# A change to a kernel

A Trainium2 kernel in Tile. Each change is traced through the code before it is run; then its result is given, and at the end why.

## The inputs

From the reference program:

~~~python
D_MODEL = 1024
BATCH = 1
SEQ = 512
DEPTH = 2
GRID_W = 64
CTX_LEN = 256
EPS = 1e-6
N_MIXERS = 4
D_MIX = D_MODEL
D_GROUP = D_MIX // N_MIXERS
A_HEADS = 4
A_DH = D_GROUP // A_HEADS
B_HEADS = 4
B_DH = D_GROUP // B_HEADS
WIN_H = 8
WIN_W = 16
C_HEADS = 4
C_DV = D_GROUP // C_HEADS
C_DK = C_DV // 2
C_GATE_RANK = 16
C_GATE_NORM = 16.0
D_HEADS = 4
D_NOPE = D_GROUP // D_HEADS
D_V = D_GROUP // D_HEADS
D_ROPE = D_NOPE // 2
ROPE_FREQS = D_ROPE // 4
ROPE_BASE = 10000.0
D_Q_RANK = 3 * D_GROUP // 4
D_KV_RANK = D_GROUP // 2
MLA_SCALE = (D_NOPE + D_ROPE) ** -0.5
Q_BLOCK = 128
CHUNK = 64
N_GROUPS = 4
EXPERTS_PER_GROUP = 8
N_EXPERTS = N_GROUPS * EXPERTS_PER_GROUP
TOP_K = 2
D_EXPERT = D_MODEL // 4
MOE_BLOCK = 256
IN_SIZES = (
    D_GROUP, D_GROUP, D_GROUP, D_GROUP, D_GROUP,
    D_GROUP, D_GROUP, D_GROUP,
    C_HEADS * C_DK, C_HEADS * C_DK, C_HEADS * C_DV, C_HEADS * C_DV,
    C_GATE_RANK, C_GATE_RANK,
    D_Q_RANK, D_KV_RANK, D_ROPE,
)
~~~

The reference program's inputs, by name, type and shape:

~~~text
x: float32 [1, 512, 1024]
c: float32 [1, 1024]
ctx: float32 [1, 256, 1024]
c_ctx: float32 [1024]
w_mod: float32 [2, 1024, 6144]
b_mod: float32 [2, 6144]
norm1_g: float32 [2, 1024]
norm2_g: float32 [2, 1024]
w_in: float32 [2, 1024, 3200]
w_out: float32 [2, 1024, 1024]
hgrn_lb_logits: float32 [2, 2, 256]
hgrn_norm_g: float32 [2, 256]
na_rpb: float32 [2, 4, 15, 31]
gla_wg_f: float32 [2, 16, 128]
gla_bg_f: float32 [2, 128]
gla_wg_b: float32 [2, 16, 128]
gla_bg_b: float32 [2, 128]
gla_norm_g: float32 [2, 256]
mla_q_norm_g: float32 [2, 192]
mla_w_uq: float32 [2, 192, 384]
mla_kv_norm_g: float32 [2, 128]
mla_w_ukv: float32 [2, 128, 512]
moe_w_rg: float32 [2, 1024, 4]
moe_b_rg: float32 [2, 4]
moe_w_re: float32 [2, 1024, 32]
moe_b_re: float32 [2, 32]
moe_w_gu: float32 [2, 32, 1024, 512]
moe_w_dn: float32 [2, 32, 256, 1024]
final_norm_g: float32 [1024]
~~~

## The kernel

This version passes the check below. Parts that the changes do not touch are left out, as marked.

~~~python
import math
from contextlib import ExitStack
import numpy as np
import concourse.bass as bass
import concourse.tile as tile
from concourse import mybir
from concourse._compat import with_exitstack
F32 = mybir.dt.float32
F32R = mybir.dt.float32r
BF16 = mybir.dt.bfloat16
I32 = mybir.dt.int32
AF = mybir.ActivationFunctionType
ALU = mybir.AluOpType
AX = mybir.AxisListType
P = 128
D = 1024
KT = 8
NT = 6
T = 768
CTXN = 256
DEPTH = 2
EPS = 1e-6
NEXP = 32
OOB = 1 << 20
C_H, C_NA, C_G, C_M = 0, 1280, 2048, 2848
# ... lines 26 to 32 stand in the diff
    cst = {}
    j = np.arange(P)[:, None]
    i = np.arange(P)[None, :]
    ident = (j == i).astype(f)
# ... lines 37 to 40 left out
    cst["masks"] = np.concatenate([ident, m_up, m_lo, half, ustrict], axis=1)
# ... lines 42 to 45 left out
    C = np.zeros((32, 512), f)
    S = np.zeros((32, 512), f)
    for d in range(32):
        a, part, q = d // 16, (d % 16) // 8, d % 8
        C[d] = co[:, a, q]
        S[d] = si[:, a, q] * (f(-1) if part == 0 else f(1))
    cst["rope"] = np.stack([C, S], axis=0)
    win = np.full((P, 4, 3, 16), -1e30, f)
    for tq in range(4):
        for m3 in range(3):
# ... lines 56 to 59 left out
            cs = np.clip(cq - 8, 0, 48)
# ... lines 61 to 71 left out
def hybrid_kernel(ctx: ExitStack, tc: tile.TileContext, a: dict, out: bass.AP, dbg=None, stop=None):
    nc = tc.nc
    V, S, G, TE = nc.vector, nc.scalar, nc.gpsimd, nc.tensor
    def dump(name, ap, dst=None):
        if dbg is not None and name in dbg:
# ... lines 77 to 82 left out
    class Pools(ExitStack):
        def pool(self, name, side="left", bufs=1):
            return self.enter_context(tc.tile_pool(name=name, bufs=bufs, side=side, reuse_waits="tile"))
        def close(self):
            if self in stacks:
                stacks.remove(self)
            if rings and rings[-1][0] is self:
                rings.pop()
            super().close()
    def pools():
        p = Pools()
        stacks.append(p)
# ... lines 95 to 98 left out
        for st_ in reversed(list(stacks)):
            st_.close()
        return True
    base = ctx.enter_context(ExitStack())
# ... lines 103 to 113 stand in the diff
            cur["pools"].close()
        cur["name"], cur["pools"] = name, pools()
# ... lines 116 to 139 stand in the diff
    def open_ring(n):
        p_ = pools()
        rings.append((p_, p_.pool("ring", side="right"), n))
        return p_
    def ring(shape, dtype=F32):
        _, p_, n_ = rings[-1]
        return p_.tile(shape, dtype, name="w", tag="w", bufs=n_)
# ... lines 147 to 152 left out
    ident, m_up, m_lo, halves, ustr = (masks[:, n, :] for n in range(5))
# ... lines 154 to 168 left out
    G.iota(iota_i, pattern=[[1, 64]], base=0, channel_multiplier=0)
# ... lines 170 to 172 left out
    G.iota(row1_i, pattern=[[2 * P, NT], [1, 2]], base=1, channel_multiplier=2)
# ... lines 174 to 195 left out
    pt = ppt()
# ... lines 197 to 203 left out
    V.tensor_tensor(lbt, lbt, bc(lbm, 0, 2), op=ALU.subtract)
# ... lines 205 to 207 left out
    V.tensor_tensor(lbt, lbt, bc(lbm, 0, 2), op=ALU.mult)
# ... lines 209 to 218 left out
    V.tensor_tensor(llb, llb, lz, op=ALU.add)
    llb_d = cp.tile([P, 4], F32, name="llb_d")
    V.tensor_tensor(llb_d, llb[:, 1], llb[:, 0], op=ALU.subtract)
    def mm(o, lhsT, rhs, start, stop, **kw):
        TE.matmul(o, lhsT, rhs, start=start, stop=stop, **kw)
    def rstd_of(dst, ss, n):
        S.activation(dst, ss, AF.Ln, bias=eps[0:dst.shape[0]], scale=1.0 / n)
        S.activation(dst, dst, AF.Exp, scale=-0.5)
    def rstd_col(ss, n):
        G.tensor_scalar(ss, ss, 1.0 / n, EPS, op0=ALU.mult, op1=ALU.add)
        G.tensor_tensor(ss, ss, mhalf, op=ALU.pow)
    def col_load(dst, vec, n, eng=None):
        with nc.allow_non_contiguous_dma(reason="small"):
            (eng or nc.sync).dma_start(dst, vec.rearrange("(k p) -> p k", k=n))
    def row_bcast(dst, vec):
        n = vec.shape[-1]
# ... lines 235 to 238 left out
    for t_ in bmt:
        V.memset(t_, 0.0)
    def modulation(L, gs):
        for g in gs:
            cs = slice(g * 512, (g + 1) * 512)
# ... lines 244 to 250 stand in the diff
                    nc.sync.dma_start(wt, a["w_mod"][L, k * P:(k + 4) * P, cs].rearrange("(k p) c -> p k c", p=P))
                for j in range(4):
                    mm(pm[32 * j:32 * j + 32, 0:P], cT[:, k, :], wt[:, k % 4, j * P:(j + 1) * P], k == 0, k == KT - 1)
# ... lines 254 to 262 stand in the diff
                for w in range(2):
                    V.scalar_tensor_tensor(ABs[L][:, w, 1], ABs[L][:, w, 1], 1.0, g1, op0=ALU.add, op1=ALU.mult)
            if g in (8, 9):
# ... lines 266 to 270 left out
                V.scalar_tensor_tensor(mr, mr, 1.0, g2, op0=ALU.add, op1=ALU.mult)
            if g >= 4:
                for w in range(2):
                    nc.sync.dma_start(MOD[L][w, cs].rearrange("(j c) -> j c", j=4),
                                      mr.rearrange("(j r) c -> j r c", r=32)[:, w, :])
            yield
    def mod_bcast(wk, L, v, w, tag):
        t = wk.tile([P, D], F32, name=tag, tag=tag, bufs=1)
        row_bcast(t, MOD[L][w, v * D:(v + 1) * D])
        return t
    def layer(L):
        last = L == DEPTH - 1
        qt0 = 2 if last else 0
        N = NT - qt0
# ... lines 285 to 295 left out
        class Env:
            safe = False
            def __init__(self, ni, ns):
                self.ni, self.ns = ni, ns
            def i(self, shape=(P, T), dtype=F32):
                return self.wi.tile(list(shape), dtype, name="i", tag="i", bufs=self.ni)
            def s(self, shape=(P, T), dtype=F32):
                return self.ws.tile(list(shape), dtype, name="s", tag="s", bufs=self.ns)
            def small(self, shape, nm, bufs=2, dtype=F32):
                return (self.ws or self.wi).tile(list(shape), dtype, name=nm, tag=nm, bufs=bufs)
        class Units(Env):
            nm = "u"
            def i(self, shape=(P, T), dtype=F32):
                return self.wi.tile(list(shape), dtype, name=self.nm, tag="u", bufs=self.ni)
            s = i
# ... lines 311 to 314 left out
        def weave(*gens):
            st_ = [[g_, 0, n_] for g_, n_ in gens]
            while st_:
                s_ = min(st_, key=lambda e_: e_[1] / e_[2])
                try:
                    next(s_[0])
                    s_[1] += 1
                except StopIteration:
                    st_.remove(s_)
        def take(g_, n_):
            for _ in range(n_):
                try:
                    next(g_)
                except StopIteration:
                    return
                yield
        def chain(*gens):
            for g_ in gens:
                yield from g_
        def norm1(E, halloc, from_y):
            n1 = pools()
            wk = n1.pool("n1p")
            AB = ABs[L]
# ... lines 338 to 354 left out
            for w in (1, 0):
                t0, cnt = TOKS[w]
                ts_ = slice(t0, t0 + cnt)
                for k in range(KT):
                    pt = ppt()
                    for n in range(cnt // P):
                        TE.transpose(pt[:, n * P:(n + 1) * P], xn[t0 // P + n][:, k * P:(k + 1) * P], ident)
                    sc, bi = AB[:, w, 1, k:k + 1], AB[:, w, 0, k:k + 1]
# ... lines 363 to 387 left out
        def fm(E, wt, c0, M, evac, groups=(0, 1)):
# ... lines 389 to 417 left out
        def safe_att(E, hpp, dk, q, k, d, cc, qsc, gsc, att):
            for li, s in enumerate((64, 32, 16, 8, 4, 2, 1, 0)):
# ... lines 420 to 435 left out
                for h in range(hpp):
                    sl = slice(h * dk, h * dk + dk)
                    for n in qtiles:
                        pa = pmm()
                        ts_ = slice(n * P, (n + 1) * P)
# ... lines 441 to 444 left out
        def recurrence(E, npt, hpp, dk, q_of, kg_of, v_of, qsc, gsc, blk, levels, gate_of, gcol, orow, safe, flag):
# ... lines 446 to 448 left out
            def prepare(q2, d):
# ... lines 450 to 458 left out
                dec = E.small([P, NT], "dec", 3)
                if shared:
                    mid = v3(cc, P)[:, :, P // 2 - 1 if d == 0 else P // 2]
                    un = E.small([P, NT], "un")
                    V.tensor_tensor(un, end, mid, op=ALU.subtract)
                    if d == 0:
                        V.tensor_tensor(dec[:, 0:5], un[:, 0:5], mid[:, 1:6], op=ALU.add)
                    else:
                        V.tensor_tensor(dec[:, 3:6], un[:, 2:5], mid[:, 3:6], op=ALU.add)
                        V.tensor_tensor(dec[:, 0:1], un[:, 5:6], mid[:, 0:1], op=ALU.add)
                        V.tensor_tensor(dec[:, 1:2], un[:, 0:1], mid[:, 1:2], op=ALU.add)
                    for sl in ((slice(0, 5),) if d == 0 else (slice(0, 2), slice(3, 6))):
                        S.activation(dec[:, sl], dec[:, sl], AF.Exp, scale=gsc)
                else:
                    e0, e1 = E.s(), E.s()
                    dd = e1 if d == 0 else e0
                    V.tensor_tensor(v3(dd, P), at_of(c, P, P - 1), v3(cc, P), op=ALU.subtract)
                    S.activation(e0, c if d == 0 else dd, AF.Exp, scale=gsc)
# ... lines 477 to 483 stand in the diff
                    if safe:
                        for t_ in atts[q2]:
                            V.memset(t_, 0.0)
                if safe:
                    safe_att(E, hpp, dk, q, k, d, cc, qsc, gsc, atts[q2])
                else:
# ... lines 490 to 492 left out
                    if shared:
                        e1, e0 = kb
                q0s[q2, d] = e0
                sts[q2, d] = (e1, dec)
            def states(q2, d):
                e1, dec = sts[q2, d]
                order = [0, 1, 2, 3, 4, 5] if d == 0 else [1, 0, 5, 4, 3, 2]
                kT = E.s((P, NT, P))
                for n0, n1 in tgroups(0, 4):
                    pt = ppt()
                    for n in range(n0, n1):
                        TE.transpose(pt[:, (n - n0) * P:(n - n0 + 1) * P], e1[:, n * P:(n + 1) * P], ident)
# ... lines 505 to 512 left out
                for a_, n in enumerate(order[:-1]):
                    nx = order[a_ + 1]
# ... lines 515 to 533 left out
            def outputs(q2):
                for f in range(W // P):
                    gate = gate_of(q2 * (W // P) + f)
                    full = None
                    for n0, n1 in tgroups(qt0, 4):
                        m = n1 - n0
                        po = ppt()
                        for n in range(n0, n1):
# ... lines 542 to 546 left out
                            for d in range(2):
                                if (d == 0 and n == 0) or (d == 1 and n == 1):
                                    continue
                                for hh in range(2):
                                    h = 2 * f + hh
                                    sl = slice(h * dk, h * dk + dk)
# ... lines 553 to 559 left out
                        ts_ = slice(n0 * P, n1 * P)
# ... lines 561 to 575 left out
        def within(E, hpp, dk, q, k, d, cc, qsc, gsc, att, blk, levels, flag, kb):
# ... lines 577 to 579 left out
            for li, s in enumerate(levels):
                half = [slice(0, s), slice(s, 2 * s)]
# ... lines 582 to 584 left out
                for dst, sg, hs, c_, src in ((lk, ksg, kp, 1.0, k), (lq, -ksg, qp, qsc, q)):
                    o_ = v3(dst[:, li], s)
                    V.tensor_tensor(o_, v3(cc, 2 * s)[:, :, hs], ref, op=ALU.subtract)
                    S.activation(o_, o_, AF.Exp, scale=sg)
                    V.scalar_tensor_tensor(o_, o_, c_, v3(src, 2 * s)[:, :, hs], op0=ALU.mult, op1=ALU.mult)
            yield
            bk, bq = E.s(), E.s()
            V.tensor_tensor(v3(bq, blk), v3(cc, blk), at_of(cc, blk, blk // 2 - 1 if d == 0 else blk // 2), op=ALU.subtract)
            ends = bass.AP(tensor=bq.tensor, offset=bq.offset, ap=[list(bq.ap[0]), [blk, T // blk], [blk - 1, 2]])
            V.tensor_reduce(flag, ends, axis=AX.XY, op=ALU.max, apply_absolute_value=True)
            if gsc != 1.0:
                G.tensor_scalar(flag, flag, gsc, None, op0=ALU.mult)
# ... lines 597 to 603 stand in the diff
            for h in range(hpp):
                sl = slice(h * dk, h * dk + dk)
                for n0, n1 in tgroups(qt0, 4):
                    pa = pmm().rearrange("p (a b) -> p a b", b=P)
                    for n in range(n0, n1):
                        t0 = n * P
                        u = n - n0
                        mm(pa[:, u, :], bk[sl, t0:t0 + P], bq[sl, t0:t0 + P], True, True, skip_group_check=True)
                        for li, s in enumerate(levels):
                            for b0 in range(0, P, 2 * s):
                                bs = slice((t0 + b0) // 2, (t0 + b0) // 2 + s)
                                lo, hi = slice(b0, b0 + s), slice(b0 + s, b0 + 2 * s)
                                jj, ii = (lo, hi) if d == 0 else (hi, lo)
                                mm(pa[jj, u, ii], lk[sl, li, bs], lq[sl, li, bs], True, True, skip_group_check=True)
# ... lines 618 to 620 left out
                    else:
                        tb = E.s((P, 4, P))
                        V.tensor_tensor(tb[:, 0:m], pa[:, 0:m], bc(m_lo, 0, m), op=ALU.mult)
                        G.tensor_tensor(att[h][:, n0:n1], att[h][:, n0:n1], tb[:, 0:m], op=ALU.add)
                    yield
        lo0 = qt0 * P
        def silus(E, c0, pieces, spill=None):
            u = [E.i(), E.i()]
            pieces.extend(u)
            wt = wchunk(E, [(c0, 256)])
            for q2 in range(2):
                if last:
                    V.memset(u[q2][:, 0:lo0], 0.0)
                t_ = E.i()
                def ev(p, t0, cnt, w, q2=q2, t_=t_):
                    S.copy(u[q2][:, t0:t0 + cnt], p)
                    V.tensor_scalar_max(t_[:, t0:t0 + cnt], p, -87.0)
                yield from fm(E, wt, q2 * P, P, ev, qgroups)
                ts_ = slice(lo0, T)
                S.activation(t_[:, ts_], t_[:, ts_], AF.Exp, scale=-1.0)
                S.activation(t_[:, ts_], t_[:, ts_], AF.Ln, bias=1.0)
                S.activation(t_[:, ts_], t_[:, ts_], AF.Exp, scale=-1.0)
                G.tensor_tensor(u[q2][:, ts_], u[q2][:, ts_], t_[:, ts_], op=ALU.mult)
                if spill is not None:
                    nc.sync.dma_start(GD[spill + q2][:, lo0:T], u[q2][:, lo0:T])
                yield
# ... lines 647 to 723 left out
        def na_project(E, nq, nk, nv):
            wt = wchunk(E, [(C_NA + 512, 256)])
            nv.extend(v_tiles(E))
            def ev(p, n):
                if n < 2:
                    V.tensor_copy(nv[n], p)
                else:
                    t_ = E.small([P, 256], "nvt", 2)
# ... lines 732 to 734 left out
            for m in range(4):
                src = NVD.rearrange("(r m c) d -> m r c d", m=4, c=16)[m]
                nc.sync.dma_start(nv[2 + m], src)
            wt = wchunk(E, [(C_NA, 256)])
            nq.extend((E.i(), E.i()))
            for q2 in range(2):
                yield from fm(E, wt, q2 * P, P, lambda p, t0, cnt, w, q2=q2: S.activation(
                    perm(nq[q2][:, t0:t0 + cnt], w), nat(p, w), AF.Copy, scale=0.125), qgroups)
            wt = wchunk(E, [(C_NA + 256, 256)])
            nk.extend((E.i(), E.i()))
            for q2 in range(2):
                yield from fm(E, wt, q2 * P, P,
# ... lines 747 to 760 stand in the diff
                if i < len(steps):
                    yield from first(*steps[i])
                if i:
                    yield from second(*steps[i - 1])
        def weighted(E, sums, vs, PT, dst, src=lambda p_: p_):
            V.reciprocal(sums, sums)
            r64 = E.small([P, 2, 64], "r64", 2)
            V.tensor_copy(r64, sums.unsqueeze(2).to_broadcast([P, 2, 64]))
            po = ppo()
            for hh in range(2):
                mm(po[64 * hh:64 * hh + 64, P:2 * P], r64[:, hh], ident, True, True, skip_group_check=True)
            rs = E.small([P, P], "rs", 2)
            S.copy(rs, po[:, P:2 * P])
            for i, v_ in enumerate(vs):
                for hh in range(2):
                    mm(po[64 * hh:64 * hh + 64, 0:P], v_[:, 64 * hh:64 * hh + 64], PT[hh][:, i, :], i == 0,
                       i == len(vs) - 1, skip_group_check=True)
            V.tensor_tensor(dst, src(po[:, 0:P]), src(rs), op=ALU.mult)
        def na(E, nq, nk, nv):
            win = E.small([P, 4, 3, 16], "win", 1)
            nc.sync.dma_start(win, a["k_win"].rearrange("p (a b c) -> p a b c", a=4, b=3))
            rp = a["na_rpb_pad"][L]
            for r in range(8):
# ... lines 784 to 786 left out
            for h in range(4):
                if h % 2 == 0:
                    btu = E.i((P, 2, 8, 48))
                bt = btu[:, h % 2]
                src = bass.AP(tensor=SHR.tensor, offset=SHR.offset + h * 960 + 7 * 64 + 15, ap=[[RW2, P], [64, 8], [1, 48]])
                nc.sync.dma_start(bt, src)
# ... lines 793 to 799 stand in the diff
                nwin = len(keys) * P
                nkey = nwin + CTXN
                qs_ = slice((tq + 2) * P, (tq + 3) * P)
# ... lines 803 to 823 stand in the diff
                todo[hp, tq] = (mx, sbs, nkey, keys)
                yield
            def values(hp, tq):
# ... lines 827 to 833 stand in the diff
                    fulls[hp] = E.s()
                if tq < 0:
                    weighted(E, mx[:, 2:4], vs, PT, fulls[hp][:, (tq + 2) * P:(tq + 3) * P])
                else:
                    weighted(E, mx[:, 2:4], vs, PT, lperm(fulls[hp], tq), lambda p_: p_.rearrange("p (r c) -> p r c", c=16))
                if tq == 3:
                    odone(E, 2 + hp, fulls[hp])
                yield
            todo = {}
            yield from ahead([(hp, tq) for hp in range(2) for tq in range(0 if last else -2, 4)], scores, values)
        def mla_project(E, cs):
            c0, c1 = E.i(), E.i()
            wt = wchunk(E, [(C_M, 128), (C_M + 192, 128)])
            yield from fm(E, wt, 0, P, lambda p, t0, cnt, w: S.copy(c0[:, t0:t0 + cnt], p), qgroups)
            yield from fm(E, wt, P, P, lambda p, t0, cnt, w: S.copy(c1[:, t0:t0 + cnt], p))
            cs.extend((c0, c1))
        def c2_project(E, c2):
            wt = wchunk(E, [(C_M + 128, 64), (C_M + 320, 32), (C_G + 768, 32)])
            yield from fm(E, wt, 0, P, lambda p, t0, cnt, w: S.copy(c2[:, t0:t0 + cnt], p))
        def mla_norms(E, cs, c2, r):
            c0, c1 = cs
            rope = [E.s((P, 512)) for _ in range(2)]
# ... lines 856 to 899 left out
        def mla_qkv(E, hu, cs, c2, w_, r):
# ... lines 901 to 909 left out
            qs, ks = ([hu() for _ in range(4)] for _ in range(2))
# ... lines 911 to 915 left out
            sl = slice(64, 96)
# ... lines 917 to 921 left out
            mv = [E.s((P, 3, 256)) for _ in range(2)]
            mv = [mv[n // 3][:, n % 3, :] for n in range(NT)]
# ... lines 924 to 928 left out
            for t_ in (2, 0, 1):
                if t_ == 2:
                    qr = E.s()
                for w in (0, 1):
                    t0, cnt = TOKS[w]
                    ts_ = slice(t0, t0 + cnt)
                    if w in qgroups:
# ... lines 936 to 938 left out
                        if t_ == 2 and w == 0:
                            rt = E.s((P, 512))
                            S.copy(rt, pm)
                            rotate(qr[:, ts_], rt, slice(0, P))
                        elif t_ == 2:
                            S.copy(qr[:, ts_], pm[:, 0:cnt])
                        else:
                            for hh in range(2):
                                S.copy(qs[2 * t_ + hh][pln[hh], ts_], pm[pln[hh], 0:cnt])
                    if t_ < 2:
                        pm = ppj()
                        mm(pm[:, 0:cnt], wk_[:, t_, :], c1[:, ts_], True, True)
                        for hh in range(2):
                            S.copy(ks[2 * t_ + hh][pln[hh], ts_], pm[pln[hh], 0:cnt])
                    yield
                if t_ == 2:
                    for h in range(4):
                        nc.sync.dma_start(qs[h][rot[h % 2], lo0:T], qr[32 * h:32 * h + 32, lo0:T])
            r.extend((qs, ks, mv))
        def mla(E, r):
            qs, ks, mv = r
            fulls, todo = {}, {}
# ... lines 961 to 977 stand in the diff
                todo[hp, n] = (mx, sbs, nkey)
                yield
            def values(hp, n):
# ... lines 981 to 987 stand in the diff
                weighted(E, mx[:, 2:4], [mv[i][:, hp * P:(hp + 1) * P] for i in range(nkey // P)], PT,
                         fulls[hp][:, n * P:(n + 1) * P])
                if n == NT - 1:
                    odone(E, 6 + hp, fulls[hp])
                yield
            yield from ahead([(hp, n) for hp in range(2) for n in qtiles], scores, values)
        if L:
# ... lines 995 to 1000 left out
        def hsplit(k):
            return tuple(hp_.tile([P, T], F32R, name="h", tag="h", bufs=2 * KT) for _ in range(2))
        def hu(shape=(P, T)):
            return hp_.tile(list(shape), F32, name="h", tag="h", bufs=2 * KT)
        E = Units(NU, 0)
# ... lines 1006 to 1008 left out
        def odone(E_, c, full):
            if 2 <= c < 6 and not E_.safe:
# ... lines 1011 to 1018 left out
        def restore(E_):
            for c in range(2, 6):
                u = E_.s()
                nc.sync.dma_start(u[:, lo0:T], OD[c - 2][:, lo0:T])
                osave(c, u)
# ... lines 1024 to 1029 stand in the diff
        drain(c2_project(E, c2), gla_project(E, gqk, gv))
        weave((gla(E, gqk, gv, c2, False), 38),
              (chain(silus(E, C_G + 512, gg, 2), na_project(E, nq, nk, nv), hgrn_z(E, zz, 0)), 24))
        phase("N")
        weave((na(E, nq, nk, nv), 60),
# ... lines 1035 to 1041 stand in the diff
        Em = Units(*(((8, 0), (13, 0))[L]))
        Em.wi = Em.ws = um.pool("um", side="right")
        Em.small, Em.nm = E.small, "um"
        def mods():
            if L == 0:
# ... lines 1047 to 1053 stand in the diff
        phase("P")
        fm_ = rp_.tile([P, 1], F32, name="fmax", tag="fmax", bufs=1)
        V.tensor_reduce(fm_, flags, axis=AX.X, op=ALU.max)
        pt = ppt()
        TE.transpose(pt[0:1, 0:P], fm_, ident)
        fx = rp_.tile([1, 1], F32, name="fx", tag="fx", bufs=1)
        V.tensor_reduce(fx, pt[0:1, 0:P], axis=AX.X, op=ALU.max)
# ... lines 1061 to 1064 left out
        with tc.If(strong > RANGE_MAX):
            E2 = Env(14, 18)
            E2.safe = True
            for part in range(2):
# ... lines 1069 to 1071 left out
                E2.wi, E2.ws = u4.pool("u4"), None
                q_s, gate_s, z_s, v_s = ([] for _ in range(4))
                g_s = []
                if part == 0:
                    drain(silus(E2, C_H, q_s), silus(E2, C_H + 1024, gate_s, 0), hgrn_z(E2, z_s, 0), hgrn_z(E2, z_s, 1),
                          hgrn_v(E2, v_s))
                else:
                    c2_s = E2.i()
                    drain(silus(E2, C_G + 512, gate_s, 2), gla_project(E2, q_s, v_s), c2_project(E2, c2_s))
# ... lines 1081 to 1099 left out
        def wslot():
            i = pieces[0] % NW
            pieces[0] += 1
            for p_, n_ in slots:
                if i < n_:
                    return wpools[p_].tile([P, 2048], F32, name=f"w{p_}", tag=f"w{p_}", bufs=n_)
# ... lines 1106 to 1126 left out
        wk = ph.pool("outp")
        ws = range(1 if last else 2)
# ... lines 1129 to 1141 left out
        for gi, tiles in enumerate(tgroups_):
            for c in range(4):
                cs = slice(c * 256, (c + 1) * 256)
# ... lines 1145 to 1174 left out
            for n in tiles:
# ... lines 1176 to 1186 left out
                for g in range(2):
                    pt = ppt()
# ... lines 1189 to 1203 left out
        wk = pr.pool("rout", side="right")
# ... lines 1205 to 1208 left out
        V.tensor_reduce(m1, gl, axis=AX.X, op=ALU.max)
        eq = sm([4], "eq4")
        i4 = bc(iota[:, 0:4], 0, N)
        V.tensor_tensor(eq, gl, m1.to_broadcast([P, N, 4]), op=ALU.is_equal)
        V.scalar_tensor_tensor(eq, eq, -64.0, i4, op0=ALU.mult, op1=ALU.add)
        gs = sm([1], "gs")
        V.tensor_reduce(gs, eq, axis=AX.X, op=ALU.min)
        V.tensor_scalar(gs, gs, 64.0, None, op0=ALU.add)
        ohg = sm([4], "ohg")
        V.tensor_tensor(ohg, i4, gs.to_broadcast([P, N, 4]), op=ALU.is_equal)
        ex = sm([4], "ex4")
        V.tensor_tensor(ex, gl, m1.to_broadcast([P, N, 4]), op=ALU.subtract)
        S.activation(ex, ex, AF.Exp)
        pg = sm([1], "pg")
        V.tensor_reduce(pg, ex, axis=AX.X, op=ALU.add)
# ... lines 1224 to 1229 left out
        V.tensor_reduce(m1, e8, axis=AX.X, op=ALU.max)
        V.tensor_tensor(e8, e8, m1.to_broadcast([P, N, 8]), op=ALU.subtract)
        S.activation(e8, e8, AF.Exp)
        V.tensor_reduce(m1, e8, axis=AX.X, op=ALU.add)
        V.reciprocal(m1, m1)
        V.tensor_tensor(e8, e8, m1.to_broadcast([P, N, 8]), op=ALU.mult)
# ... lines 1236 to 1239 left out
        for r in range(2):
            mw = sm([1], f"w{r}")
# ... lines 1242 to 1256 left out
        V.tensor_tensor(wsum, wv_[0], wv_[1], op=ALU.add)
        V.reciprocal(wsum, wsum)
        V.tensor_tensor(wsum, wsum, pg, op=ALU.mult)
# ... lines 1260 to 1268 left out
        pm = pmm()
# ... lines 1270 to 1291 left out
        def slot_table(wk, b0, nb, toki, dsti):
            pI = pmm()[:, 0:32].rearrange("p (b a) -> p b a", b=2)
            for b in range(nb):
# ... lines 1295 to 1300 left out
                for n in qtiles:
                    for r in range(2):
                        for h in range(2):
                            mm(pI[64 * h:64 * h + 64, b, :], ohs[r][:, n, :],
                               MR[:, r, n].rearrange("p (a t) -> p t a", t=2)[:, h], n == qt0 and r == 0,
                               n == NT - 1 and r == 1, skip_group_check=True)
# ... lines 1307 to 1313 left out
        tabs = [[rp_.tile([P, 1, 16], I32, name=f"{n_}{b}", tag=f"{n_}{b}", bufs=1) for n_ in ("tok", "dst")]
                for b in range(2)]
        for b in range(2):
            slot_table(wk, b, 1, *tabs[b])
        pr.close()
        ph.close()
        if halt(f"route{L}"):
            return False
# ... lines 1322 to 1329 stand in the diff
        def gather(xg, tid):
            G.indirect_dma_start(out=xg, out_offset=None, in_=H2,
                                 in_offset=bass.IndirectOffsetOnAxis(ap=tid, axis=0),
                                 bounds_check=T - 1, oob_is_err=False)
        def block_in(xg):
            xT = wk.tile([P, KT, P], F32, name="xT", tag="xT", bufs=2)
            for g in range(2):
                pt = ppt()
                for u in range(4):
                    k = 4 * g + u
                    TE.transpose(pt[:, u * P:(u + 1) * P], xg[:, k * P:(k + 1) * P], ident)
                (S.copy if g else V.tensor_copy)(xT[:, 4 * g:4 * g + 4, :], pt.rearrange("p (a b) -> p a b", b=P))
            return xT
        def block_up(w_, xT):
            pm = pmm()
            for k in range(KT):
                for h in range(2):
                    hs = slice(64 * h, 64 * h + 64)
                    mm(pm[hs, :], xT[:, k, hs], w_[h][k // 4][:, k % 4, :], k == 0, k == KT - 1)
# ... lines 1349 to 1352 left out
        def block_down(w_, ac, dst):
            pt = ppt()
            for u in range(2):
                TE.transpose(pt[:, u * P:(u + 1) * P], ac[:, u * P:(u + 1) * P], ident)
            aT = wk.tile([P, 2, P], F32, name="aT", tag="aT", bufs=2)
            V.tensor_copy(aT, pt[:, 0:256].rearrange("p (a b) -> p a b", b=P))
            ye = wk.tile([P, D], F32, name="ye", tag="ye", bufs=2)
            py = psc()
            for c in range(2):
                for k in range(2):
                    for h in range(2):
                        hs = slice(64 * h, 64 * h + 64)
                        mm(py[hs, c, :], aT[:, k, hs], w_[h][2][:, k, c * 512:(c + 1) * 512], k == 0, k == 1)
                (S.copy if c else V.tensor_copy)(ye[:, c * 512:(c + 1) * 512], py[:, c, :])
            G.indirect_dma_start(out=Y2, out_offset=bass.IndirectOffsetOnAxis(ap=dst, axis=0), in_=ye, in_offset=None,
                                 bounds_check=2 * T - 1, oob_is_err=False)
        NP = NEXP // 2
# ... lines 1370 to 1377 stand in the diff
        for p_ in range(-1, NP):
            prefetch(max(0, min(6 * max(p_, 0) + NW, 3 * NEXP) - len(loaded)), False)
            w_ = [loaded[6 * p_ + 3 * h:6 * p_ + 3 * h + 3] for h in range(2)] if p_ >= 0 else None
# ... lines 1381 to 1390 stand in the diff
            if p_ < 0:
                continue
            block_down(w_, acs.pop(p_), tabs[0][1][:, 0, p_:p_ + 1])
            with tc.If(cregs[p_] > 64):
                block_down(w_, block_up(w_, block_in(xgx[p_ % 2])), tabs[1][1][:, 0, p_:p_ + 1])
        with tc.If(cregs[NP] > 128):
            for b in range(2, 12, 2):
                t_, d_ = (wk.tile([P, 2, 16], I32, name=n_, tag=n_, bufs=1) for n_ in ("ti", "di"))
                slot_table(wk, b, 2, t_, d_)
                for i_, v_ in enumerate((t_, d_)):
                    for b_ in range(2):
                        nc.sync.dma_start(TBL[:, :, (b - 2 + b_) * 2 + i_].rearrange("a p -> p a"), v_[:, b_, :])
            pieces[0] = 0
            with tc.For_i(0, NP) as e:
                w_ = [[expert_part(wgu[bass.ds(e * 2 + h, 1)].rearrange("o k c -> (o k) c"),
# ... lines 1406 to 1409 left out
                for b in range(10):
                    gather(xgs[b % 2], ix[:, 2 * b:2 * b + 1])
# ... lines 1412 to 1424 left out
    rp_ = base.enter_context(tc.tile_pool(name="rp", bufs=1, side="left", reuse_waits="tile"))
# ... lines 1426 to 1430 left out
    wk = fp.pool("fin")
# ... lines 1432 to 1434 left out
    for n in range(2, NT):
# ... lines 1436 to 1440 left out
        o_ = wk.tile([P, D], F32, name="o_", tag="o_", bufs=2)
        S.activation(o_, xt, AF.Square, accum_out=ss)
        rstd_col(ss, D)
        V.scalar_tensor_tensor(o_, xt, ss, gf, op0=ALU.mult, op1=ALU.mult)
# ... lines 1445 to 1471 left out
~~~

## The check

Each version is built for the chip and then run in the instruction-level simulator with its race detector on. The run must end, and the outputs must be finite and agree with the reference within bounds. A version can fail by a data race, a semaphore race, a deadlock, NaN or inf, wrong values, a read of memory that it has not written, or a refusal by the build. The simulator fills memory that was never written with NaN and refuses most reads of bytes that still belong to an earlier tile. Tile gives a tile its slot at its first write; tiles of one tag take their slots in the order in which the code first writes them, while other ready work may be reordered; a deadlock over slots is found when the kernel is built.

## Change 1, to the kernel above

~~~diff
--- before.py
+++ after.py
@@ -26,7 +26,7 @@
 RANGE_MAX = 40
 RING = 5
 SLOTS = ((2, 10, 2, 4), (4, 10, 2, 2))
-NU = 33
+NU, NX = 26, 7
 TOKS = ((256, 512), (0, 256))
 def constants():
     f = np.float32
@@ -103,11 +103,10 @@
     cp = base.enter_context(tc.tile_pool(name="cp", bufs=1, side="left", reuse_waits="tile"))
     dr = base.enter_context(tc.tile_pool(name="dr", bufs=1, space=bass.MemoryType.DRAM))
     PHASES = dict(P=dict(pj=(2, 1), mm=(4, 1), pt=(2, 1)),
-                  N=dict(sc=(2, 2), pj=(2, 1), at=(1, 1), po=(1, 1)),
-                  C=dict(sc=(2, 2), at=(1, 1), mm=(1, 1), pt=(1, 1), hb=(1, 1)),
+                  N=dict(sc=(2, 2), pj=(2, 1), at=(1, 1), hb=(1, 1)),
+                  C=dict(s3=(1, 3), at=(2, 1), mm=(1, 1), pt=(1, 1), hb=(1, 1)),
                   M=dict(mm=(3, 1), sc=(1, 2), pt=(2, 1), po=(1, 1)))
-    ALIAS = dict(po="pt", md="mm", pj="sc", at="pt")
-    HALF = dict(po=0, md=256)
+    ALIAS = dict(po="pt", md="mm", at="pt")
     cur = {}
     def phase(name):
         if cur:
@@ -116,24 +115,33 @@
         cur["pool"] = {t: cur["pools"].enter_context(
             tc.tile_pool(name=f"ps{name}{t}", bufs=1, space=bass.MemoryType.PSUM, reuse_waits="tile"))
             for t in PHASES[name]}
-        cur["hb"] = psum("hb") if "hb" in PHASES[name] else None
+        for t in ("hb", "s3"):
+            cur[t] = psum(t) if t in PHASES[name] else None
+        cur["pj"] = cur["md"] = 0
     def psum(tag):
         tags = PHASES[cur["name"]]
         if tag not in tags:
-            if cur["hb"] is not None and tag in HALF:
-                return cur["hb"][:, HALF[tag]:HALF[tag] + 256]
             tag = ALIAS[tag]
         n, banks = tags[tag]
-        return cur["pool"][tag].tile([P, 512] if banks == 1 else [P, banks, 512], F32, name=tag, tag=tag, bufs=n)
+        return cur["pool"][tag].tile([P, 512 * banks] if banks != 2 else [P, 2, 512], F32, name=tag, tag=tag, bufs=n)
     def pmm():
         return psum("mm")
     def ppj():
-        t = psum("pj")
-        return t[:, 0, :] if len(t.shape) == 3 else t
+        if "pj" in PHASES[cur["name"]]:
+            return psum("pj")
+        cur["pj"] += 1
+        o = cur["pj"] % 3 * 512
+        return cur["s3"][:, o:o + 512]
     def ppt():
         return psum("pt")
     def ppo():
-        return psum("po")
+        return cur["hb"][:, 0:256] if cur["hb"] is not None else psum("po")
+    def pmd():
+        if cur["hb"] is None:
+            return psum("md")[:, 0:P]
+        cur["md"] += 1
+        o = 256 + cur["md"] % 2 * P
+        return cur["hb"][:, o:o + P]
     def psc():
         return psum("sc")
     rings = []
@@ -244,7 +252,7 @@
             bt = bmt[g % 2]
             for w in range(2):
                 nc.sync.dma_start(bt.rearrange("(j r) c -> j r c", r=32)[:, w, :], a["b_mod"][L, cs].rearrange("(j c) -> j c", j=4))
-            pm = psum("md")
+            pm = pmd()
             for k in range(KT):
                 if k % 4 == 0:
                     wt = ring([P, 4, 512])
@@ -254,9 +262,9 @@
             mr = cp.tile([P, P], F32, name="mr", tag="mr", bufs=2)
             V.tensor_tensor(mr, pm[:, 0:P], bt, op=ALU.add)
             if g < 4:
-                TE.transpose(pm[:, P:2 * P], mr, ident)
+                TE.transpose(pm[:, 0:P], mr, ident)
                 V.tensor_copy(ABs[L][:, :, g // 2, 4 * (g % 2):4 * (g % 2) + 4],
-                              pm[:, P:2 * P].rearrange("p (j c) -> p c j", j=4)[:, 0:2, :])
+                              pm[:, 0:P].rearrange("p (j c) -> p c j", j=4)[:, 0:2, :])
             if g == 3:
                 g1 = cp.tile([P, KT], F32, name="g1", tag="g1", bufs=1)
                 col_load(g1, a["norm1_g"][L], KT)
@@ -477,7 +485,7 @@
                     S.activation(e1, dd if d == 0 else cc, AF.Exp, scale=gsc)
                     S.activation(dec, end, AF.Exp, scale=gsc)
                     V.scalar_tensor_tensor(e0, e0, qsc, q, op0=ALU.mult, op1=ALU.mult)
-                    V.tensor_tensor(e1, e1, k, op=ALU.mult)
+                    (V if safe else G).tensor_tensor(e1, e1, k, op=ALU.mult)
                 yield
                 if d == 0:
                     atts[q2] = [E.s((P, NT, P)) for _ in range(hpp)]
@@ -597,7 +605,7 @@
             V.tensor_scalar(bq, bq, RANGE_MAX / gsc, -RANGE_MAX / gsc, op0=ALU.min, op1=ALU.max)
             S.activation(bk, bq, AF.Exp, scale=ksg)
             S.activation(bq, bq, AF.Exp, scale=-ksg)
-            V.tensor_tensor(bk, bk, k, op=ALU.mult)
+            G.tensor_tensor(bk, bk, k, op=ALU.mult)
             V.scalar_tensor_tensor(bq, bq, qsc, q, op0=ALU.mult, op1=ALU.mult)
             kb.extend((bk, bq))
             yield
@@ -747,14 +755,15 @@
                               lambda p, t0, cnt, w, q2=q2: V.tensor_copy(perm(nk[q2][:, t0:t0 + cnt], w), nat(p, w)))
         def lperm(ap, m):
             return ap[:, CTXN:T].rearrange("p (r m c) -> p m r c", m=4, c=16)[:, m]
-        def transposed(E, sb, nkey):
+        def transposed(E, sb, nkey, odd):
             pT = E.s((P, NT, P))
             for u0 in range(0, nkey // P, 4):
                 m = min(4, nkey // P - u0)
-                pt = psum("at")
+                spare = u0 and cur["name"] == "N"
+                pt = cur["hb"][:, 256 + P * odd:256 + P * odd + P] if spare else psum("at")
                 for u in range(m):
                     TE.transpose(pt[:, u * P:(u + 1) * P], sb[:, (u0 + u) * P:(u0 + u + 1) * P], ident)
-                (S.copy if u0 else V.tensor_copy)(pT[:, u0:u0 + m, :], pt[:, 0:m * P].rearrange("p (a b) -> p a b", b=P))
+                (S.copy if odd or u0 else V.tensor_copy)(pT[:, u0:u0 + m, :], pt[:, 0:m * P].rearrange("p (a b) -> p a b", b=P))
             return pT
         def ahead(steps, first, second):
             for i in range(len(steps) + 1):
@@ -793,7 +802,7 @@
                 bts.append(bt)
             bms = [E.i((P, 768)) for _ in range(2)]
             for t_ in bms:
-                G.memset(t_[:, 384:640], 0.0)
+                G.memset(t_[:, 512:768], 0.0)
             fulls = {}
             def scores(hp, tq):
                 keys = [m for m in (tq - 1, tq, tq + 1) if 0 <= m < 4] if tq >= 0 else []
@@ -803,21 +812,21 @@
                 scs = [psc().rearrange("p a b -> p (a b)") for _ in range(2)]
                 for hh in range(2):
                     sl = slice(64 * hh, 64 * hh + 64)
-                    mm(scs[hh][:, 512:512 + CTXN], nq[hp][sl, qs_], nk[hp][sl, 0:CTXN], True, True)
+                    mm(scs[hh][:, 512:768], nq[hp][sl, qs_], nk[hp][sl, 0:CTXN], True, True)
                     if keys:
                         mm(scs[hh][:, 512 - nwin:512], nq[hp][sl, qs_], nk[hp][sl, (2 + keys[0]) * P:(3 + keys[-1]) * P],
                            True, True)
                         m30 = keys[0] - tq + 1
                         m31 = m30 + len(keys)
-                        G.tensor_tensor(bms[hh][:, 384 - nwin:384].rearrange("p (m r c) -> p m r c", r=8, c=16),
+                        G.tensor_tensor(bms[hh][:, 512 - nwin:512].rearrange("p (m r c) -> p m r c", r=8, c=16),
                                         bts[2 * hp + hh].rearrange("p r (m c) -> p m r c", c=16)[:, m30:m31],
                                         bc(win[:, tq, m30:m31, :], 1, 8), op=ALU.add)
                 yield
                 mx = E.small([P, 4], "mx", 4)
                 sbs = [E.s() for _ in range(2)]
                 for hh in range(2):
-                    V.tensor_tensor_reduce(out=sbs[hh][:, 0:nkey], in0=scs[hh][:, 512 - nwin:512 + CTXN],
-                                           in1=bms[hh][:, 384 - nwin:640], scale=-1.0, scalar=3e38, op0=ALU.add, op1=ALU.min,
+                    V.tensor_tensor_reduce(out=sbs[hh][:, 0:nkey], in0=scs[hh][:, 768 - nkey:768],
+                                           in1=bms[hh][:, 768 - nkey:768], scale=-1.0, scalar=3e38, op0=ALU.add, op1=ALU.min,
                                            accum_out=mx[:, hh:hh + 1])
                     S.activation(sbs[hh][:, 0:nkey], sbs[hh][:, 0:nkey], AF.Exp, bias=mx[:, hh:hh + 1], scale=-1.0,
                                  accum_out=mx[:, 2 + hh:3 + hh])
@@ -827,7 +836,7 @@
                 mx, sbs, nkey, keys = todo.pop((hp, tq))
                 PT = []
                 for hh in range(2):
-                    PT.append(transposed(E, sbs[hh], nkey))
+                    PT.append(transposed(E, sbs[hh], nkey, hh))
                     yield
                 vs = [nv[n][:, hp * P:(hp + 1) * P] for n in [2 + m for m in keys] + [0, 1]]
                 if hp not in fulls:
@@ -961,17 +970,18 @@
             def scores(hp, n):
                 nkey = T if n >= 2 else CTXN
                 ts_ = slice(n * P, (n + 1) * P)
-                scs = [psc() for _ in range(2)]
+                s3 = cur["s3"]
                 for hh in range(2):
-                    for u0 in range(0, nkey, 512):
-                        un = min(512, nkey - u0)
-                        sl = slice(0, 96 + 32 * hh)
-                        mm(scs[hh][:, u0 // 512, 0:un], qs[2 * hp + hh][sl, ts_], ks[2 * hp + hh][sl, u0:u0 + un], True, True)
+                    for u0, un in (((0, 512), (512, 256)), ((0, 256), (256, 512)))[hh]:
+                        if u0 < nkey:
+                            sl = slice(0, 96 + 32 * hh)
+                            mm(s3[:, 768 * hh + u0:768 * hh + min(u0 + un, nkey)], qs[2 * hp + hh][sl, ts_],
+                               ks[2 * hp + hh][sl, u0:min(u0 + un, nkey)], True, True, skip_group_check=True)
                 yield
                 mx = E.small([P, 4], "mx", 4)
                 sbs = [E.s() for _ in range(2)]
                 for hh in range(2):
-                    scf = scs[hh].rearrange("p a b -> p (a b)")[:, 0:nkey]
+                    scf = s3[:, 768 * hh:768 * hh + nkey]
                     V.tensor_reduce(mx[:, hh:hh + 1], scf, axis=AX.X, op=ALU.min)
                     S.activation(sbs[hh][:, 0:nkey], scf, AF.Exp, bias=mx[:, hh:hh + 1], scale=-1.0,
                                  accum_out=mx[:, 2 + hh:3 + hh])
@@ -981,7 +991,7 @@
                 mx, sbs, nkey = todo.pop((hp, n))
                 PT = []
                 for hh in range(2):
-                    PT.append(transposed(E, sbs[hh], nkey))
+                    PT.append(transposed(E, sbs[hh], nkey, hh))
                     yield
                 if hp not in fulls:
                     fulls[hp] = E.s()
@@ -1024,6 +1034,9 @@
                 yield
         u2 = pools()
         E.wi = E.ws = u2.pool("u2")
+        Ex = Units(NX, 0)
+        Ex.wi = Ex.ws = u2.pool("ux")
+        Ex.small, Ex.nm = E.small, "ux"
         nq, nk, nv, hq, hg, gg, zz, gs, hv, gqk, gv, cs, mw, mr_ = ([] for _ in range(14))
         ln_exp()
         c2 = E.i()
@@ -1035,7 +1048,7 @@
               (chain(silus(E, C_H, hq), hgrn_gates(E, zz, gs, 0), hgrn_v(E, hv), hgrn_z(E, zz, 1)), 18))
         hgrn_ = hgrn(E, zz, gs, hv, hq, False)
         phase("C")
-        weave((take(hgrn_, 8), 8), (chain(mla_project(E, cs), silus(E, C_H + 1024, hg, 0), mla_norms(E, cs, c2, mw)), 12))
+        weave((take(hgrn_, 8), 8), (chain(mla_project(E, cs), mla_norms(Ex, cs, c2, mw), silus(E, C_H + 1024, hg, 0)), 12))
         rn.close()
         rn = open_ring(2)
         um = pools()
@@ -1047,7 +1060,7 @@
                 yield from modulation(0, range(4, 12))
                 yield from modulation(1, range(12))
         weave((hgrn_, 48),
-              (chain(mla_qkv(Em, hu, cs, c2, mw, mr_), restore(E), mla(Em, mr_)), 72), (mods(), 20))
+              (chain(mla_qkv(Em, hu, cs, c2, mw, mr_), restore(Ex), mla(Em, mr_)), 72), (mods(), 20))
         um.close()
         rn.close()
         u2.close()
@@ -1322,8 +1335,8 @@
         wk = eb.pool("moeb")
         wpools[2] = eb.pool("moew2", side="right")
         wpools[3] = eb.pool("moew3")
-        NX = 3
-        xgs = [wk.tile([P, D], F32, name=f"xg{i}") for i in range(NX)]
+        NG = 3
+        xgs = [wk.tile([P, D], F32, name=f"xg{i}") for i in range(NG)]
         xgx = [wk.tile([P, D], F32, name=f"xgx{i}") for i in range(2)]
         for t_ in xgs + xgx:
             G.memset(t_, 0.0)
@@ -1370,8 +1383,8 @@
         cregs = [nc.values_load(cnti[0:1, p_:p_ + 1], min_val=0, max_val=T) for p_ in range(NP + 1)]
         def rows(p_):
             if p_ < NP:
-                gather(xgs[p_ % NX], tabs[0][0][:, 0, p_:p_ + 1])
-        for p_ in range(NX):
+                gather(xgs[p_ % NG], tabs[0][0][:, 0, p_:p_ + 1])
+        for p_ in range(NG):
             rows(p_)
         acs = {}
         xT = None
@@ -1381,10 +1394,10 @@
             nx = p_ + 1
             if nx < NP:
                 wn = [loaded[6 * nx + 3 * h:6 * nx + 3 * h + 3] for h in range(2)]
-                xT = xT or block_in(xgs[nx % NX])
-                rows(nx + NX)
+                xT = xT or block_in(xgs[nx % NG])
+                rows(nx + NG)
                 acs[nx] = block_up(wn, xT)
-                xT = block_in(xgs[(nx + 1) % NX]) if nx + 1 < NP else None
+                xT = block_in(xgs[(nx + 1) % NG]) if nx + 1 < NP else None
             if nx < NP:
                 with tc.If(cregs[nx] > 64):
                     gather(xgx[nx % 2], tabs[1][0][:, 0, nx:nx + 1])
~~~

### Trace

**1. Inventory, in diff order.**
- Constants: `NU` 33 becomes 26, and `NX` = 7 is new.
- `PHASES`: N is now sc, pj, at, hb. C is now s3 (3 banks), at (2), mm, pt, hb. `ALIAS` loses pj and `HALF` is gone.
- `phase`/`psum`: `cur["hb"]`, `cur["s3"]` and the counters pj and md are set. A 3-bank tile is `[P, 1536]`.
- `ppj`, `ppo`, `pmd`: slices of s3 and hb where those tiles exist.
- `modulation`: `pmd()`, with the `mr` transpose written back into `pm[:, 0:P]`.
- `prepare`, `within`: two multiplies go to G.
- `transposed`: a parity argument, with a spare region in hb for phase N.
- `na`: the bias columns move up by 128.
- `mla` scores: one s3 tile holds two 768-column halves.
- `Ex`: a 7-slot pool used by `mla_norms` and `restore`. The hg silus moves after the norms.
- MoE: the local `NX` is renamed `NG`.

**2. PSUM bank count.** P is 2+4+2 = 8. N is 4+2+1+1 = 8. C is 3+2+1+1+1 = 8. M is 3+2+2+1 = 8. All fit the eight banks.

**3. Names in each phase.** Could a tag miss both `PHASES` and `ALIAS`? In N, `ppo` returns `cur["hb"][:, 0:256]`, so the missing po is never looked up. `psum("at")` is present, and so is `psum("pj")`. In N, md resolved to mm before and mm was absent, so `modulation` did not run in N; now it would land in hb. In C the printed caller of `psc`, in `mla`, now uses `cur["s3"]`. `recurrence` also runs in P, which has no sc, so it needs none in C. In M, a call of `ppj` would index None; the printed MoE bodies call `pmm`, `ppt` and `psc`. Some of the callers in `outp` are left out. `cur["hb"]` and `cur["s3"]` are assigned after `cur["name"]` and after the pool dictionary, and `psum` reads just those two.

**4. Rotation of `ppj` in C.** Calls give columns 512, 1024, 0, 512, each a whole bank. Could a slice be overwritten while an older user still needs it? The previous ring for pj in C was `sc=(2, 2)`. In code order each projection in C is read out before the next call, so at most one is live at once. Three positions cover one. The printed readers in `mla_qkv` take columns `0:cnt` or all 512 of `pm`, and the shape matches. `mla` follows `mla_qkv` in the same `chain`, so its scores do not overlay live projections in program order.

**5. s3 in `mla` scores.** For nkey = 768, hh = 0 writes 0:512 (bank 0) and 512:768 (bank 1). hh = 1 writes 768:1024 (bank 1) and 1024:1536 (bank 2). No matmul crosses a bank. For nkey = 256, hh = 0 writes 0:256 and hh = 1 writes 768:1024; the second pieces fail `u0 < nkey` (512 and 256). The reads `768 * hh : 768 * hh + nkey` cover exactly those bytes.
Bank 1 carries two `start` matmuls on the same quadrants. The Trainium skill's PSUM page says the flag clears bits and not data. Each of these is a complete one-shot product, so the first result remains.

**6. Collision on bank 1.** `S.activation` of hh = 0 reads banks 0 and 1 while `V.tensor_reduce` of hh = 1 wants banks 1 and 2. Unordered, that is a `PSUM_COLLISION`, since reads against reads count. Both are accesses of one tile, s3, and Tile orders any two engines on one bank within a tensor. The next step's matmuls into bank 1 get the same order against the readers. This costs overlap but is ordered.

**7. hb in phase N.** The largest na window is nwin = 384, nkey = 640, so the `u0 = 4` piece has m = 1 and writes 128 columns: 256:384 for hh = 0 and 384:512 for hh = 1. `weighted` uses 0:256. Columns are disjoint and within one bank.
Can a transpose break the accumulation in `weighted`? Its loop issues up to five matmuls per half with `i == 0` as start, on quadrants 0-1 and 2-3, with no yield between. A transpose placed inside would clear the bits and lose a partial sum. In code order the transposes of both halves come before `weighted`, and the next ones come after the yield. The matmuls are in one tensor's bank and keep queue order on TensorE. The skill states that matmuls start and complete in program order. Edge tiles have nkey 512 and tq < 0 has nkey 256, so neither takes the spare region.

**8. `modulation` in hb.** md alternates between 384:512 and 256:384. `mr` is read out of pm before `TE.transpose(pm[:, 0:P], mr, ident)`, which depends on `mr`, so the overwrite follows the read. Then V copies the result out. That transpose is fp32 and overwrites. The `w` reads address `pm[:, 0:P]` only, with `c` = 32 rows per j as before. Its eight-step accumulation has no yield between k = 0 and k = 7, so code order keeps po starts and md groups apart.

**9. GpSimd multiplies.** `e1`, `k`, `bk` come from `E.s()`/`E.i()` tiles in SBUF, and none is PSUM. Operands and outputs are fp32 on the same partitions. The reader of `bk` is a TensorE matmul, and the semaphore comes from Tile.

**10. na columns.** Zeros sit at 512:768 and bias at 512-nwin:512. Reads are 768-nkey:768, and nkey = nwin + 256 gives 512-nwin. For nwin = 384 that is 128:768, all written. For nwin = 0 it is 512:768. The score slice has the same bounds, so the pairing holds.

**11. `NX` name.** A remaining assignment `NX = 3` inside `layer` would have made `Units(NX, 0)` an unbound local. Every printed use is `NG`, so the module value 7 is read.

**12. Slots.** Space: 26 + 7 = 33 slots of 3072 bytes, unchanged. Does 26 suffice? Near the end of `na`: nq, nk one each, nv 2, btu 1, bms 2, full 1, sbs 4, pT 2 = 14. Beside them are c2 1, hq 2, hv 2, and about 6 for zz/gs, so near 25. In the middle, na holds about 17 and the other side about 8, again 25. The bodies of `hgrn_gates` and `hgrn_z` are left out, so the count is approximate but close to 26. In C, `mla_norms` temporaries leave the ring, and the hg pieces come later, which lowers its demand.
`Ex` holds two rope tiles, the weight tiles `wq` and `wk_`, and the norm temporaries. `restore(Ex)` comes after `mla_qkv` in the same chain, so any norm tile still held has its last reader earlier in code. `Ex.small = E.small` is a bound method and finds E's pool.

**13. Weighing.** The riskiest new access is the shared bank 1 of s3; it closes by both halves being slices of one `cur["s3"]` tile. hb in N closes by disjoint columns and code order. What remains open is the slot total of 26 (a deadlock at build if one tile too few) and callers in unprinted lines. No printed line shows a fault, so the forecast is that the version passes.

Verdict before the run: it passes the check (chance of passing: 74 in 100).

### Result

The version passed the check.

## Why change 1 passed

A near version failed with a data race:

~~~text
PsumBankConflict: PSUM bank conflict (core 0): PE WRITE(s3_1867) and the earlier PE WRITE(s3_1867) both use PSUM bank 1, partitions 0-31, and nothing orders them: the earlier instruction is PE instruction #1140 and engine PE is only synchronized with PE instructions through #1138. PSUM collision: two Tensor Engine matmuls from different row tiles (stationary operands at SBUF partitions 0 and 64, tiling mode 64x128) write the same PSUM bank quadrant (partitions 0-127 and 0-127) without ordering. The PE array runs different row tiles of one tiling mode concurrently; on trn2 this is NRT error 1004 (PSUM_COLLISION) at 4 or more fp32 columns per matmul and silently wrong sums at 1-2 columns.
[cut]
~~~

From that version to this one (the hunks that bear on the fault; 5 others are left out):

~~~diff
--- before.py
+++ after.py
@@ -104,5 +104,5 @@
     dr = base.enter_context(tc.tile_pool(name="dr", bufs=1, space=bass.MemoryType.DRAM))
     PHASES = dict(P=dict(pj=(2, 1), mm=(4, 1), pt=(2, 1)),
-                  N=dict(s3=(1, 3), pj=(2, 1), at=(2, 1), po=(1, 1)),
+                  N=dict(sc=(2, 2), pj=(2, 1), at=(1, 1), hb=(1, 1)),
                   C=dict(s3=(1, 3), at=(2, 1), mm=(1, 1), pt=(1, 1), hb=(1, 1)),
                   M=dict(mm=(3, 1), sc=(1, 2), pt=(2, 1), po=(1, 1)))
@@ -810,16 +810,14 @@
                 nkey = nwin + CTXN
                 qs_ = slice((tq + 2) * P, (tq + 3) * P)
-                s3 = cur["s3"]
+                scs = [psc().rearrange("p a b -> p (a b)") for _ in range(2)]
                 for hh in range(2):
                     sl = slice(64 * hh, 64 * hh + 64)
-                    c_, w_ = ((512, 512 - nwin), (768, 1024))[hh]
-                    mm(s3[:, c_:c_ + CTXN], nq[hp][sl, qs_], nk[hp][sl, 0:CTXN], True, True, skip_group_check=True)
+                    mm(scs[hh][:, 512:768], nq[hp][sl, qs_], nk[hp][sl, 0:CTXN], True, True)
                     if keys:
-                        mm(s3[:, w_:w_ + nwin], nq[hp][sl, qs_], nk[hp][sl, (2 + keys[0]) * P:(3 + keys[-1]) * P],
-                           True, True, skip_group_check=True)
+                        mm(scs[hh][:, 512 - nwin:512], nq[hp][sl, qs_], nk[hp][sl, (2 + keys[0]) * P:(3 + keys[-1]) * P],
+                           True, True)
                         m30 = keys[0] - tq + 1
                         m31 = m30 + len(keys)
-                        w_ -= 768 * hh
-                        G.tensor_tensor(bms[hh][:, w_:w_ + nwin].rearrange("p (m r c) -> p m r c", r=8, c=16),
+                        G.tensor_tensor(bms[hh][:, 512 - nwin:512].rearrange("p (m r c) -> p m r c", r=8, c=16),
                                         bts[2 * hp + hh].rearrange("p r (m c) -> p m r c", c=16)[:, m30:m31],
                                         bc(win[:, tq, m30:m31, :], 1, 8), op=ALU.add)
@@ -828,6 +826,6 @@
                 sbs = [E.s() for _ in range(2)]
                 for hh in range(2):
-                    V.tensor_tensor_reduce(out=sbs[hh][:, 0:nkey], in0=s3[:, (768 - nkey, 768)[hh]:(768, 768 + nkey)[hh]],
-                                           in1=bms[hh][:, (768 - nkey, 0)[hh]:(768, nkey)[hh]], scale=-1.0, scalar=3e38, op0=ALU.add, op1=ALU.min,
+                    V.tensor_tensor_reduce(out=sbs[hh][:, 0:nkey], in0=scs[hh][:, 768 - nkey:768],
+                                           in1=bms[hh][:, 768 - nkey:768], scale=-1.0, scalar=3e38, op0=ALU.add, op1=ALU.min,
                                            accum_out=mx[:, hh:hh + 1])
                     S.activation(sbs[hh][:, 0:nkey], sbs[hh][:, 0:nkey], AF.Exp, bias=mx[:, hh:hh + 1], scale=-1.0,
~~~

The place most likely to break is a PSUM bank that two TensorE matmuls from different row tiles write. In `na` the two heads contract over `sl = slice(64 * hh, 64 * hh + 64)`, so their stationary operands start at SBUF partitions 0 and 64.

The near version put both heads into one `s3` tile. Its second head began with `mm(s3[:, c_:c_ + CTXN], ...)` at column 768, and its first head's context scores went to 512:768. Both are in bank 1. The message names that bank, the row tiles at partitions 0 and 64 in mode 64x128, and the missing order. By those columns the two heads' context matmuls are the only ones of `na` that meet in one bank.

This version gives each head its own tile: `scs = [psc().rearrange("p a b -> p (a b)") for _ in range(2)]` over `sc=(2, 2)`. The two heads then share no bank.

In phase C `mla` does share bank 1 of `s3` between heads. There the operands are `sl = slice(0, 96 + 32 * hh)`, so both start at partition 0 and span 96 or 128 rows. They are not distinct row tiles, and queue order on TensorE suffices.

The rule is in the message and in the Trainium skill's PSUM page: matmuls from different row tiles of one tiling mode may not write one bank quadrant without ordering.

On a chip. No chip run of this version is shown, and a pass in the simulator leaves that open.

The trace in hindsight. The forecast was right. Step 13 decided it, but its reason for `s3`, "both halves being slices of one `cur["s3"]` tile", is insufficient: the near version's halves were also slices of one tile, and it raced. What closes bank 1 is the start at partition 0 for both heads in `mla`. Steps 5 and 6 never test row tiles.

Step 7's matmuls "keep queue order on TensorE" omits the same test; the `ident` transposes and `weighted` contract over all 128 partitions.

Step 12's 14 counts the tiles still in use near the end of `na`, and its items 2, 2, 1, 2, 1, 4, 2 sum to it: `extend((E.i(), E.i()))` makes two tiles each for nq and nk, but there only the `hp = 1` tile of each is still read.

The pass settles the slot doubt; steps 3 and 12 leaned on left-out lines.

To carry over. When a change packs scores of two heads into one PSUM tile, check for each shared bank quadrant the SBUF start partitions and heights of the stationary operands: slices at partitions 0 and 64 in one tiling mode are different row tiles that queue order does not separate, while operands that both start at 0 and span 96 or 128 rows passed here.
